# A change to a kernel

A Trainium2 kernel in raw Bass. Each change is traced through the code before it is run; then its result is given, and at the end why.

## The inputs

From the reference program:

~~~python
D_MODEL = 1024
BATCH = 1
SEQ = 512
DEPTH = 1
GRID_W = 64
CTX_LEN = 256
N_MIXERS = 4
D_FF = 4 * D_MODEL
N_MOD = 6
EPS = 1e-6
CONV_W = 3
HG_HEAD_DIM = 128
HG_HEADS = D_MODEL // HG_HEAD_DIM
HG_CHUNK = 32
S5_GROUP = 16
S5_GROUPS = D_MODEL // S5_GROUP
S5_STATE = 64
S5_DT_MIN = 1e-3
S5_DT_MAX = 1e-1
NA_HEADS = 16
NA_HEAD_DIM = D_MODEL // NA_HEADS
NA_ROWS = 8
NA_COLS = 16
NA_STRIP = 2 * NA_COLS
DEPTH_2 = 2
N_ATTN_HEADS = 8
HEAD_DIM = D_MODEL // 16
ATTN_DIM = N_ATTN_HEADS * HEAD_DIM
Q_BLOCK = 128
FORGET_BIAS_MEAN = 3.0
POOL_WINDOWS = (2, 4, 8, 16)
N_POOL_GROUPS = len(POOL_WINDOWS)
POOL_GROUP_DIM = D_MODEL // 8
POOL_DIM = N_POOL_GROUPS * POOL_GROUP_DIM
EVEN_IN_DIM = 3 * ATTN_DIM + N_ATTN_HEADS + POOL_DIM
EVEN_MIX_DIM = ATTN_DIM + POOL_DIM
CONV_DIM = D_MODEL
CONV_WIDTH = 31
D_FF_2 = 2816
FFN_CONV_WIDTH = 3
N_EVEN = (DEPTH_2 + 1) // 2
N_ODD = DEPTH_2 // 2
_drawn_inputs = setup_inputs
def setup_inputs(seed=0):
    out = dict(first_inputs(seed))
    for name, value in second_inputs(seed + 1).items():
        if name != "x":
            out[name + "_2"] = value
    return out
def setup_inputs(seed=0):
    import zlib
    import numpy as np
    out = dict(_drawn_inputs(seed))
    spreads = {}
    factors = {'norm_gains': 3.136,
     'even_q_norm_g_2': 6.268,
     'even_k_norm_g_2': 4.957,
     'odd_dw_b_2': 3.386,
     'odd_ln_b_2': 6.951,
     'ffn_conv_b_2': 3.341,
     'odd_norm_g_2': 3.405,
     'odd_ln_g_2': 3.218}
    for name, (base, spread) in spreads.items():
        noise = np.random.default_rng([zlib.crc32(name.encode()), seed]).standard_normal(out[name].shape)
        drawn = base * np.exp(spread * noise) if base else spread * noise
        out[name] = jnp.asarray(drawn.astype(out[name].dtype))
    for name, factor in factors.items():
        out[name] = (out[name] * factor).astype(out[name].dtype)
    return out
~~~

## The kernel

This version passes the check below. Parts that the changes do not touch are left out, as marked.

~~~python
from contextlib import ExitStack
import concourse.bass as bass
from concourse import mybir
F32 = mybir.dt.float32
F32R = mybir.dt.float32r
ALU = mybir.AluOpType
ACT = mybir.ActivationFunctionType
AX = mybir.AxisListType
ds = bass.ds
P = 128
T = 512
TB = T // P
D = 1024
DC = D // P
# ... lines 15 to 17 left out
HEADS, DH = 8, 64
# ... lines 19 to 22 left out
TAPS_PE = (0, 3, 4, 4, 4, 5, 9, 13)
TAPS_ADD = (10, 10, 10, 10, 10, 10, 9, 7)
TAPS_EARLY = 10
TAPS_DVE = tuple(TAPS - a - b for a, b in zip(TAPS_PE, TAPS_ADD))
# ... lines 27 to 29 left out
UW = 256
MASKED = 1e30
LN_EXP, SILU, SIGMOID = "natural_log_exp_and_others", "silu_and_others", "sigmoid_and_others"
U_SCIN, U_SCOUT, U_MLP = 0, 12, 16
U_EVEN = U_MLP + 32
U_EOUT = U_EVEN + 8
U_PW1 = U_EOUT + 4 + 34
# ... lines 37 to 40 left out
ROWS, TILE_ROWS = {}, []
for _names in ([("ada_b", 48), ("gains", 32), ("sc_conv", 24), ("c", 8)],
# ... lines 43 to 51 left out
    TILE_ROWS.append(_row)
VT = len(TILE_ROWS)
# ... lines 54 to 71 stand in the diff
EVEN_COLUMNS = (1544, 1800, 0, 512, 256, 768, 1024, 1280)
QK_TILES = (0, 1, 4, 5, 2, 3, 6, 7)
POOL_TILES = (0, 1, 4, 5)
S_BANKS, POOL_BANK = (0, 1, 2), 3
def program(nc, i, out):
    ctx = ExitStack()
    with ctx:
        base = (nc.sbuf_base + 63) // 64 * 64
        def at(name, kib, shape, dt=F32):
            return nc.alloc_sbuf_tensor_at(name, shape, dt, offset=base + int(kib * 1024))
        def sem(name):
            return ctx.enter_context(nc.semaphore(name))
        X = at("X", 0, [P, DC, T])
        XH = at("XH", 16, [P, DC, T], F32R)
        XL = at("XL", 32, [P, DC, T], F32R)
        OT = at("OT", 16, [P, TB, T])
# ... lines 88 to 93 stand in the diff
        RAW = at("RAW", 80, [P, 2, 8, UW])
        WH = at("WH", 96, [P, 2, 8, UW], F32R)
# ... lines 96 to 101 stand in the diff
        VCOL = at("VCOL", 145, [P, sum(TILE_ROWS)])
        MACC = at("MACC", 148.5, [P, 6 * D])
# ... lines 104 to 106 left out
        CV = at("CV", 148.5, [P, DC, T])
        ARAW = at("ARAW", 172.5, [P, 2, 8, UW])
        FRAW = at("FRAW", 172.5, [P, 8, P])
        FH = at("FH", 176.5, [P, 8, P], F32R)
        FL = at("FL", 180.5, [P, 8, P], F32R)
        DG = at("DG", 172.5, [P, 2, max(TAPS_PE), P])
# ... lines 113 to 119 left out
        PR = at("PR", 180.5, [P, 2, T])
        PT = at("PT", 188.5, [P, 2, T])
        TA = at("TA", 188.5, [P, 2, T])
        TF = at("TF", 192.5, [P, 2, T])
        POOLED = [at("POOLED0", 186.5, [P, T])] + [at(f"POOLED{g}", 192.5 + 2 * g, [P, T]) for g in (1, 2, 3)]
        CA = at("CA", 188.5, [8, 2, 256 + T])
        ZP = at("ZP", 196.5, [P, 2, 2 + T])
        R = at("R", 200.75, [P, T])
        SQ = at("SQ", 202.75, [P, T])
        IDENT = at("IDENT", 204.75, [P, P], F32R)
        ONES = at("ONES", 205.25, [P, P])
        BD = at("BD", 205.75, [P, P])
        MASK = at("MASK", 206.25, [P, P], F32R)
        small = at("small", 206.75, [P, 136])
        PS_ = ctx.enter_context(nc.psum_tensor("PSUM", [P, 8, T], F32))
        ST_BANK, COL_BANK = 4, 5
        TURN_BANKS, LAST_BANKS = (6, 7, 4, 5), (2, 3, 6, 7)
        TAP_BANKS, SUM_BANK, SQUARE_BANK = ((4, 5), (6, 7)), 4, 5
        def col(name, k=0, n=1):
            t, r = ROWS[name]
            return VCOL[:, ds(k + (TILE_COL[t] + r), n)] if not isinstance(k, int) else \
                VCOL[:, TILE_COL[t] + r + k:TILE_COL[t] + r + k + n]
        def sc_(k, n=1):
            return small[:, k:k + n]
# ... lines 144 to 157 stand in the diff
        s_sqp = sem("square_summed_by_pe")
        s_ss, s_ln, s_r = sem("channel_sum"), sem("ln_of_sum"), sem("rms_ready")
        sp_t, sp_y, sp_h = sem("split_scaled"), sem("split_shifted"), sem("split_hi")
# ... lines 161 to 163 left out
        c_z, c_t, c_y, c_g, c_h = (sem("gconv_" + x) for x in ("cv", "centre", "taps", "gated", "hi"))
# ... lines 165 to 183 left out
        n_c, n_t, n_a, n_h = (sem("ln_" + x) for x in ("centred", "scaled", "silu", "hi"))
        s_zero = sem("pads_cleared")
# ... lines 186 to 205 stand in the diff
                t, r = ROWS[name]
                sp.dma_start(VROW[r:r + n, t, :], ap).then_inc(s_vin if t else s_vin0, 16)
            def r128(ap):
                return ap.rearrange("(r p) -> r p", p=P)
            rows("c", r128(i["c"][0]), 8)
# ... lines 211 to 219 stand in the diff
            rows("ln_g", r128(i["odd_ln_g_2"][0]), 8)
            rows("ln_b", r128(i["odd_ln_b_2"][0]), 8)
            rows("ffn_norm", i["ffn_norm_g_2"].rearrange("g (r p) -> (g r) p", p=P), 16)
            rows("pool_scale", r128(i["even_pool_scale_2"][0]), 4)
            for name in ("q", "k"):
                t, r = ROWS[name + "_g"]
                for half in range(2):
                    sp.dma_start(VROW[r:r + 1, t, half * DH:half * DH + DH], i[f"even_{name}_norm_g_2"]
                                 ).then_inc(s_vin, 16)
# ... lines 229 to 231 left out
            for layer in range(2):
                for tap in range(3):
# ... lines 234 to 256 stand in the diff
                    for j in range(2):
                        load(it * 2 + (U_MLP + 8 * g + j), j, w_in, it * (2 * UW) + (g * D + j * UW))
                with sp.Fori(0, 2) as it:
# ... lines 260 to 276 left out
            def feed_forward(layer):
                up, down = wview("ffn_w_up_2", layer), wview("ffn_w_down_2", layer)
                u = U_FFN[layer]
                for first, steps, kn in GROUPS:
# ... lines 281 to 284 left out
                    with sp.Fori(0, 2) as it:
                        for j in range(2):
                            load(it * 2 + (u + j), j, down, it * (2 * UW) + j * UW, 2 * first, kn)
                    u += 4
            feed_forward(0)
# ... lines 290 to 296 stand in the diff
                for j in range(2):
                    load(it * 2 + (U_PW2 + j), j, pw2, it * (2 * UW) + j * UW)
            feed_forward(1)
            rows_out = out[0].rearrange("(b p) d -> p b d", p=P)
            for n in range(3):
                sp.wait_ge(s_yc, 2 * n + 4)
# ... lines 303 to 308 left out
        def _(pool):
# ... lines 310 to 377 left out
            add_scaled(7)
        @block.scalar
# ... lines 380 to 388 stand in the diff
                act.activation(WH[:, j, a:b, :], RAW[:, j, a:b, :], ACT.Copy).then_inc(s_hi, 1)
            def prep_late(u):
                hi_half(u, 1, 0)
                hi_half(u, 1, 1)
            def square(stat, m, src):
# ... lines 394 to 400 left out
                act.activation(TF[:, m % 2 if isinstance(m, int) else 0, :], src, ACT.Square).then_inc(s_sqr, 1)
            def m_at_least(m, n):
                return not isinstance(m, int) or m >= n
            def rms(stat, scale):
                act.wait_ge(s_ss, stat + 1)
# ... lines 406 to 418 stand in the diff
                    act.activation(XH[:, c, :], TA[:, c % 2, :], ACT.Copy, scale=col(gain, k + c)).then_inc(sp_h, 1)
            def split_unscaled(stat, c, gain, k):
                act.wait_ge(s_xu, 8 * stat + c + 1)
                act.activation(XH[:, c, :], X[:, c, :], ACT.Copy, scale=col(gain, k + c)).then_inc(sp_g, 1)
            act.wait_ge(s_ve, 1)
            act.activation(sc_(S_CS, 8), col("c", 0, 8), ACT.Silu).then_inc(s_cs, 1)
# ... lines 425 to 439 stand in the diff
                        n = 2 * step + c
# ... lines 441 to 447 stand in the diff
                        act.wait_ge(c_g, n + 1)
                        act.activation(HH[:, n, :], TA[:, c, :], ACT.Copy).then_inc(c_h, 1)
# ... lines 450 to 688 left out
            for n in range(3):
                for half in range(2):
                    turned_copy(2 * n + 2 + half, n)
        @block.vector
# ... lines 693 to 699 stand in the diff
                lo_half(u, 1, 0)
                lo_half(u, 1, 1)
            def clear_sum(stat):
                dve.memset(SQ[:, :], 0.0).then_inc(s_sqa, 1)
            def add_square(stat, m):
                dve.wait_ge(s_sqr, 8 * stat + m + 1)
                dve.wait_ge(s_sqa, 9 * summed_before(stat) + 1 + m)
                tt(SQ[:, :], SQ[:, :], TF[:, m % 2, :], ALU.add).then_inc(s_sqa, 1)
# ... lines 708 to 721 stand in the diff
                def scaled(c):
                    tt(TA[:, c % 2, :], X[:, c, :], R[:, :], ALU.mult).then_inc(sp_t, 1)
                scaled(0)
                scaled(1)
                for c in range(DC):
                    dve.wait_ge(sp_h, 8 * m + c + 1)
                    if gain is None:
                        tt(XL[:, c, :], TF[:, c % 2, :], XH[:, c, :].bitcast(F32), ALU.subtract).then_inc(s_x, 1)
                    else:
                        stt(XL[:, c, :], TA[:, c % 2, :], col(gain, k + c), XH[:, c, :].bitcast(F32), ALU.mult,
                            ALU.subtract).then_inc(s_x, 1)
                    if c + 2 < DC:
                        if gain is not None:
                            dve.wait_ge(s_x, (0, 8, 40)[m] + c + 1)
                        scaled(c + 2)
# ... lines 737 to 756 left out
            def residual_window(u, j, n, stat=None, dst=X, first=False, prep=True, gain=None, k=0):
                dve.wait_ge(s_mm, u + 1)
                for c in range(2):
                    d = dst[:, ds(n + c, 1), :] if not isinstance(n, int) else dst[:, n + c:n + c + 1, :]
                    src = PS_[:, 2 * j + c:2 * j + c + 1, :]
# ... lines 762 to 773 left out
                if prep and not (stat is not None and n == 6 and gain is None):
                    lo_half(u + 2, j, 0)
                    lo_half(u + 2, j, 1)
# ... lines 777 to 814 stand in the diff
                elif u % 3 == 1:
                    dve.wait_ge(s_ev, u)
                    for c in range(2):
                        tt(ZP[:, c, 1:T + 1], banks(j, c), TF[:, c, :], ALU.mult).then_inc(c_z, 1)
                    dve.wait_ge(c_z, 2 * step + 2)
                    dve.tensor_copy(sc_(S_DUMP), sc_(S_EPS)).then_inc(s_ev, 1)
                    for tap, off in ((0, 0), (2, 2)):
                        for c in range(2):
# ... lines 823 to 825 left out
                            else:
                                dve.wait_ge(c_y, 4 * step + c + 1)
                            stt(TA[:, c, :], ZP[:, c, off:off + T], col("sc_conv", 8 * tap + n), TA[:, c, :],
                                ALU.mult, ALU.add).then_inc(c_y, 1)
# ... lines 830 to 862 stand in the diff
                with dve.Fori(0, 2) as it:
                    for j in range(2):
                        u = it * 2 + (U_MLP + 8 * g + j)
                        dve.wait_ge(s_mm, u + 1)
# ... lines 867 to 1106 left out
            for b in range(TB):
                dve.wait_ge(s_yr, b + 1)
                tt(XROW[:, b, 3 * UW:D], PS_[:, LAST_BANKS[b], 0:UW], XROW[:, b, 3 * UW:D], ALU.add).then_inc(s_ya, 1)
# ... lines 1110 to 1120 stand in the diff
                    for c in range(2):
                        wh, wl = (w[:, j, k, c * P:c * P + P] for w in (WH, WL))
                        o = PS_[:, 2 * j + c, :]
                        pe.matmul(o, wh, mh[:, k, :], start=(k == 0), stop=False)
                        pe.matmul(o, wh, ml[:, k, :], start=False, stop=False)
                        mm = pe.matmul(o, wl, mh[:, k, :], start=False, stop=(k == kn - 1))
                mm.then_inc(s_mm, 1)
# ... lines 1128 to 1135 left out
            def keep_busy(n, bank=7):
                for _ in range(n):
                    pe.matmul(PS_[:, bank, :], IDENT[:, :].bitcast(F32), VCOL[:, 0:T], start=True, stop=True)
            def channel_sum(stat):
                pe.wait_ge(s_sqa, 9 * summed_before(stat) + 9)
                if stat:
                    pe.wait_ge(s_r, stat)
                pe.matmul(PS_[:, ST_BANK, :], ONES[:, :], SQ[:, :], start=True, stop=True).then_inc(s_ss, 1)
            def square_to_sum(stat, m):
                pe.wait_ge(s_sqr, 8 * stat + m + 1)
# ... lines 1146 to 1203 stand in the diff
            for g in range(4):
                x_units(U_MLP + 8 * g, 4, 8)
                h_units(U_MLP + 8 * g + 4, 4, 8 + 8 * g)
            keep_busy(2)
# ... lines 1208 to 1219 stand in the diff
                pe.matmul(o, FH[:, k, :], XL[:, k, :], start=False, stop=False)
                mm = pe.matmul(o, FL[:, k, :], XH[:, k, :], start=False, stop=(k == 7))
                if k == 7:
                    mm.then_inc(s_f, 1)
                for c in range(2):
                    wh, wl = (w[:, 0, k, c * P:c * P + P] for w in (WH, WL))
# ... lines 1226 to 1228 left out
                    mm = pe.matmul(o, wl, XH[:, k, :], start=False, stop=(k == 7))
# ... lines 1230 to 1234 left out
            for b in range(TB):
                mm = pe.matmul(PS_[:, ST_BANK, b:b + 1], R[0:1, b * P:b * P + P], ONES[0:1, 0:1], start=True, stop=True)
# ... lines 1237 to 1245 left out
                if p >= 3:
                    head_sums(2 * (p - 3))
# ... lines 1248 to 1254 stand in the diff
                        xh, xl = (x[:, k, b * P:b * P + P] for x in (XH, XL))
                        pe.matmul(o, xh, WH[:, j, k, :], start=(k == 0), stop=False)
                        pe.matmul(o, xl, WH[:, j, k, :], start=False, stop=False)
                        mm = pe.matmul(o, xh, WL[:, j, k, :], start=False, stop=(k == 7))
                mm.then_inc(s_mm, 1)
# ... lines 1260 to 1265 left out
            for s in range(4 * HEADS + 3):
# ... lines 1267 to 1287 left out
                if s >= 3:
# ... lines 1289 to 1292 left out
                    for b in range(k % 4 + 1):
                        mm = pe.matmul(PS_[:, 6 + k % 2, 0:DH], PT[:, k % 2, b * P:b * P + P],
# ... lines 1295 to 1302 left out
            def out_chunk(u, n):
                j = u % 2
                if n < 4:
                    k, xh, xl = 4 + n, HHP[:, POOL_TILES[n], :], HLP[:, POOL_TILES[n], :]
# ... lines 1307 to 1313 stand in the diff
                for c in range(2):
                    wh, wl = (w[:, j, k, c * P:c * P + P] for w in (WH, WL))
# ... lines 1316 to 1318 left out
                    mm = pe.matmul(o, wl, xh, start=False, stop=(n == 7))
# ... lines 1320 to 1331 left out
                for n in range(4, 8):
                    out_chunk(u, n)
# ... lines 1334 to 1339 stand in the diff
                    if first == 0:
                        product(u, 0, XH, XL, 8, s_x, 32 if layer == 0 else 56, (ST_F0, ST_F1)[layer])
                        product(u + 1, 1, XH, XL, 8, s_x, 32 if layer == 0 else 56)
                        x_units(u + 2, 2 * steps - 2, 32 if layer == 0 else 56)
# ... lines 1344 to 1351 stand in the diff
            def turned(nth, n):
                for half in range(2):
                    bank = TURN_BANKS[(nth + half) % 4]
                    for b in range(2):
                        for c in range(2):
                            tr = pe.transpose(PS_[:, bank, b * UW + c * P:b * UW + c * P + P],
                                              X[:, 2 * n + c, (2 * half + b) * P:(2 * half + b) * P + P], IDENT[:, :].bitcast(F32))
                    tr.then_inc(s_yt, 1)
# ... lines 1360 to 1367 stand in the diff
                pe.wait_ge(s_ev, u + 2)
# ... lines 1369 to 1375 stand in the diff
                        pe.wait_ge(s_yc, 4)
                        turned(6, 2)
# ... lines 1378 to 1380 left out
                    for k in range(kn):
# ... lines 1382 to 1384 left out
                        mm = pe.matmul(o, xh, WL[:, j, k, :], start=False, stop=(k == kn - 1))
# ... lines 1386 to 1390 left out
            def taps(n):
# ... lines 1392 to 1397 left out
                for k in range(TAPS_PE[n]):
                    pe.wait_ge(g_d, first + (k + 1))
                    tap = TAPS - TAPS_PE[n] + k
                    mm = pe.matmul(o, DG[:, n % 2, k, :], UPAD[:, n, tap:tap + T], start=(k == 0),
                                   stop=(n == 1 and k == TAPS_PE[n] - 1))
                if n >= 2:
                    mm = pe.matmul(o, MASK[:, :].bitcast(F32), CV[:, 0, :], start=False, stop=True)
                mm.then_inc(g_m, 1)
            def unit_with_taps(n):
                u, j = U_PW1 + n, n % 2
# ... lines 1408 to 1414 stand in the diff
                    for c in range(2):
                        wh, wl = (w[:, j, k, c * P:c * P + P] for w in (WH, WL))
# ... lines 1417 to 1419 left out
                        mm = pe.matmul(o, wl, XH[:, k, :], start=False, stop=(k == 7))
# ... lines 1421 to 1434 left out
            for n in range(POOL_SUMS + 1, DC):
                pe.wait_ge(g_x, n + 1)
                mm = pe.matmul(PS_[:, SUM_BANK, :], ONES[:, :], CV[:, n, :], start=False, stop=(n == DC - 1))
                if n == DC - 1:
                    mm.then_inc(n_1, 1)
                pe.wait_ge(n_q, n + 1)
                pe.matmul(PS_[:, SQUARE_BANK, :], ONES[:, :], TA[:, n % 2, :], start=False, stop=(n == DC - 1)
                          ).then_inc(n_s, 1)
# ... lines 1443 to 1449 stand in the diff
                        for j in units:
                            for c in range(2):
                                wh, wl = (w[:, j, k, c * P:c * P + P] for w in (WH, WL))
# ... lines 1453 to 1455 left out
                                mm = pe.matmul(o, wl, HH[:, k, :], start=False, stop=(k == 7))
# ... lines 1457 to 1482 left out
~~~

## The check

Each version is built for the chip and then run in the instruction-level simulator with its race detector on. The run must end, and the outputs must be finite and agree with the reference within bounds. A version can fail by a data race, a semaphore race, a deadlock, NaN or inf, wrong values, a read of memory that it has not written, or a refusal by the build. The simulator fills memory that was never written with NaN and refuses most reads of bytes that still belong to an earlier tile.

## Change 1, to the kernel above

~~~diff
--- before.py
+++ after.py
@@ -54,18 +54,20 @@
 TILE_COL = [sum(TILE_ROWS[:t]) for t in range(VT)]
 S_EPS, S_BF, S_CS, S_MOD, S_DUMP = 0, 1, 2, 10, 58
 S_MN, S_RS, S_RR = 112, 120, 128
-S_GS0, S_MG0, S_GS1, S_MG1, S_Q8, S_RT = 66, 74, 82, 90, 98, 100
+S_GS0, S_MG0, S_GS1, S_MG1, S_Q8, S_RT, S_B1 = 66, 74, 82, 90, 98, 100, 104
 ST_X0, ST_Y0, ST_X1, ST_Y1, ST_X2, ST_F0, ST_X3, ST_F1 = range(8)
-def summed(a):
-    return (a // 2 + 1, (a + 1) // 2) if a < 8 else (a - 3, 4)
-def window_mods(u):
-    first = 8 + u + (u + 2) // 3
-    return range(first, first + (2 if u % 3 == 0 else 1))
+FIRST = 3
+WINDOW_MODS = {2: (8,), 3: (9, 10), 4: (11,), 5: (12,), 6: (13, 14), 7: (15,), 8: (16,), 9: (17, 18), 10: (19,),
+               11: (20,), 12: (21,), 13: (22,), 14: (23,)}
+def halves(u, n):
+    return u * 2 + (n - 2 * FIRST)
+def pieces(i, u):
+    return FIRST * i + u + 1
 def scaled_tap(n, k):
     return sum(TAPS_ADD[:n]) + k
 def added_tap(n, k):
     return scaled_tap(n, k) - n - 1
-SUMMED_BY_PE = (ST_X1, ST_X2)
+SUMMED_BY_PE = (ST_X0, ST_X1, ST_X2)
 def summed_before(stat):
     return stat - sum(other < stat for other in SUMMED_BY_PE)
 ROOT_LATE = (ST_X2, ST_F0, ST_F1)
@@ -88,6 +90,9 @@
         HH = at("HH", 48, [P, 8, T], F32R)
         HL = at("HL", 64, [P, 8, T], F32R)
         VROW = at("VROW", 48, [P, VT, P])
+        RAW_3 = at("RAW_3", 56, [P, 8, UW])
+        WH_3 = at("WH_3", 64, [P, 8, UW], F32R)
+        WL_3 = at("WL_3", 72, [P, 8, UW], F32R)
         CR = at("CR", 48, [97, HEADS, T])
         UP = at("UP", 64, [P, 4, 16 + T])
         PA = at("PA", 72.5, [P, 2, 16 + T])
@@ -96,6 +101,7 @@
         WL = at("WL", 112, [P, 2, 8, UW], F32R)
         Y = at("Y", 128, [P, DC, T])
         XROW = at("XROW", 128, [P, TB, D])
+        ARAW_2 = at("ARAW_2", 128, [P, 2, 8, UW])
         QK = at("QK", 128, [P, 8, T])
         HHP = at("HHP", 128, [P, 8, T], F32R)
         UPAD = at("UPAD", 128, [P, DC, PADU + T])
@@ -144,14 +150,17 @@
         s_raw = [sem("unit_loaded_even"), sem("unit_loaded_odd")]
         s_gate = [sem("gate_columns_loaded_even"), sem("gate_columns_loaded_odd")]
         s_hi, s_lo = sem("half_unit_hi"), sem("half_unit_lo")
+        s_raw0 = [sem(f"first_pieces_loaded_{i}") for i in range(4)]
+        s_hi0, s_lo0 = sem("first_piece_hi"), sem("first_piece_lo")
         s_mm, s_ev = sem("unit_multiplied"), sem("unit_banks_emptied")
         s_x, s_h = sem("input_chunk_ready"), sem("hidden_chunk_ready")
         s_xin = sem("x_rows_loaded")
         s_vin0, s_vin, s_vin2 = sem("first_vectors_loaded"), sem("vectors_loaded"), sem("bf_loaded")
         s_const, s_const0 = sem("constants_ready"), sem("constants_cleared")
-        s_xt, s_xe, s_vt, s_ve = sem("x_turned"), sem("x_copied"), sem("vectors_turned"), sem("vectors_copied")
+        s_xt, s_vt, s_ve = sem("x_turned"), sem("vectors_turned"), sem("vectors_copied")
         s_cs, s_sm = sem("silu_c"), sem("small_vector_step")
         s_ar = [sem("mod_weights_even"), sem("mod_weights_odd")]
+        s_ar2 = [sem("mod_weights_2_scale"), sem("mod_weights_2_shift")]
         s_ad, s_as, s_ap = sem("mod_unit_summed"), sem("mod_step"), sem("mod_unit_multiplied")
         s_ac = sem("mod_columns")
         s_xu, s_sqr, s_sqa = sem("chunk_to_square"), sem("chunk_squared"), sem("square_sum_step")
@@ -186,20 +195,41 @@
         s_yt, s_out = sem("out_turned"), sem("out_stored")
         s_yc, s_yr, s_ya = sem("turned_columns_copied"), sem("last_rows_multiplied"), sem("last_rows_added")
         block = ctx.enter_context(nc.Block())
+        def first_unit(u, i):
+            k = slice(2 * i, 2 * i + 2)
+            if u < 2:
+                return RAW[:, u, k, :], WH[:, u, k, :], WL[:, u, k, :]
+            return RAW_3[:, k, :], WH_3[:, k, :], WL_3[:, k, :]
         def wview(name, layer=0):
             return i[name][layer].rearrange("(k p) n -> p k n", p=P)
         @block.sync
         def _(sp):
             def load(u, j, w, c0, k0=0, kn=8):
-                if not (isinstance(u, int) and u < 2):
-                    sp.wait_ge(s_lo, u * 2 - 2)
+                if isinstance(u, int) and u < FIRST + 2:
+                    sp.wait_ge(s_lo0, pieces(3, u % 2))
+                else:
+                    sp.wait_ge(s_lo, halves(u - 2, 2))
                 sp.dma_start(RAW[:, j, 0:kn, :], w[:, k0:k0 + kn, ds(c0, UW)]).then_inc(s_raw[j], 16)
             def load_mod(a):
-                if a in (3, 5, 7, 9):
-                    sp.wait_ge(s_ap, summed(a - 2)[1])
-                elif a >= 2:
-                    sp.wait_ge(s_ad, summed(a - 2)[0])
+                if a == 9:
+                    sp.wait_ge(s_ap, 3)
+                else:
+                    sp.wait_ge(s_ad, 3 if a == 8 else a - 5)
                 sp.dma_start(ARAW[:, a % 2], ada[:, :, a * UW:a * UW + UW]).then_inc(s_ar[a % 2], 16)
+            def load_first_mod(i, part):
+                a = (4 + i, i)[part]
+                if i == 1:
+                    sp.wait_ge(s_xt, DC)
+                elif i >= 2:
+                    sp.wait_ge((s_ad, s_ap)[part], i - 1)
+                dst, done = ((ARAW, s_ar), (ARAW_2, s_ar2))[i % 2]
+                sp.dma_start(dst[:, part], ada[:, :, a * UW:a * UW + UW]).then_inc(done[part], 16)
+            def load_first_pieces(i):
+                for u in range(FIRST):
+                    sp.dma_start(first_unit(u, i)[0], scin[:, 2 * i:2 * i + 2, order[u]:order[u] + UW]
+                                 ).then_inc(s_raw0[i], 16)
+            scin, scout = wview("sc_w_in"), wview("sc_w_out")
+            order = (D, 2 * D, 0)
             ada = wview("ada_w")
             x_rows = i["x"][0].rearrange("(b p) d -> p b d", p=P)
             def rows(name, ap, n):
@@ -211,9 +241,16 @@
             rows("ada_b", r128(i["ada_b"][0]), 48)
             rows("gains", i["norm_gains"][0].rearrange("g (r p) -> (g r) p", p=P), 32)
             rows("sc_conv", i["sc_conv"][0].rearrange("g (r p) -> (g r) p", p=P), 24)
-            load_mod(0)
-            load_mod(1)
+            load_first_mod(0, 0)
             sp.dma_start(XROW[:, :, :], x_rows).then_inc(s_xin, 16)
+            load_first_mod(0, 1)
+            load_first_pieces(0)
+            load_first_mod(1, 0)
+            load_first_mod(1, 1)
+            load_first_pieces(1)
+            load_first_mod(2, 0)
+            load_first_mod(2, 1)
+            load_first_pieces(2)
             rows("even_norm", r128(i["even_norm_g_2"][0]), 8)
             rows("odd_norm", r128(i["odd_norm_g_2"][0]), 8)
             rows("dw_b", r128(i["odd_dw_b_2"][0]), 8)
@@ -234,23 +271,20 @@
                     rows(f"fw{layer}{tap}", r128(i["ffn_conv_w_2"][layer, tap]), 2 * NG)
                 rows(f"fb{layer}", r128(i["ffn_conv_b_2"][layer]), 2 * NG)
             sp.dma_start(small[0:8, S_BF:S_BF + 1], i["even_b_f_2"].rearrange("a h -> h a")).then_inc(s_vin2, 16)
-            scin, scout = wview("sc_w_in"), wview("sc_w_out")
-            order = (D, 2 * D, 0)
-            load(0, 0, scin, order[0])
-            load(1, 1, scin, order[1])
-            for a in range(2, 8):
-                load_mod(a)
-            for u in range(2, 16):
+            load_first_mod(3, 0)
+            load_first_mod(3, 1)
+            load_first_pieces(3)
+            for u in range(FIRST, 16):
                 if u < 12:
                     load(u, u % 2, scin, order[u % 3] + u // 3 * UW)
                 else:
                     load(u, u % 2, scout, (u - 12) * UW)
-                if u < 4:
-                    load_mod(6 + u)
-                else:
-                    for a in window_mods(u - 4):
-                        if a + 2 < 24:
-                            load_mod(a + 2)
+                if u == FIRST + 1:
+                    load_mod(8)
+                    load_mod(9)
+                for a in WINDOW_MODS.get(u - 4, ()):
+                    load_mod(a + 2)
+            load_mod(23)
             w_in, w_out = wview("mlp_w_in"), wview("mlp_w_out")
             for g in range(4):
                 with sp.Fori(0, 2) as it:
@@ -290,7 +324,7 @@
             pw1, pw2 = wview("odd_w_pw1_2"), wview("odd_w_pw2_2")
             pw1 = pw1.rearrange("p k (h n) -> p k h n", h=2)
             for n in range(DC):
-                sp.wait_ge(s_lo, (U_PW1 + n) * 2 - 2)
+                sp.wait_ge(s_lo, halves(U_PW1 + n - 2, 2))
                 sp.dma_start(RAW[:, n % 2, :, 0:P], pw1[:, :, 0, n * P:n * P + P]).then_inc(s_raw[n % 2], 16)
                 sp.dma_start(RAW[:, n % 2, :, P:UW], pw1[:, :, 1, n * P:n * P + P]).then_inc(s_gate[n % 2], 16)
             with sp.Fori(0, 2) as it:
@@ -380,9 +414,8 @@
         def _(act):
             def hi_half(u, j, half, kn=8):
                 if half == 0:
-                    if not (isinstance(u, int) and u < 2):
-                        act.wait_ge(s_mm, u - 1)
-                    act.wait_ge(s_raw[j], (u - j) * 8 + 16)
+                    act.wait_ge(s_mm, u - 1)
+                    act.wait_ge(s_raw[j], u * 8 - (16, 8)[j])
                     if isinstance(u, int) and U_PW1 <= u < U_PW2:
                         act.wait_ge(s_gate[j], (u - U_PW1 - j) * 8 + 16)
                 a, b = (0, 4) if half == 0 else (4, kn)
@@ -406,13 +439,18 @@
                 act.activation(R[:, :], PS_[:, ST_BANK, :], ACT.Ln, bias=sc_(S_EPS), scale=scale).then_inc(s_ln, 1)
                 act.wait_ge(s_ln, stat + 1)
                 act.activation(R[:, :], R[:, :], ACT.Exp, scale=-0.5).then_inc(s_r, 1)
-            def split_shift(m, gs, sh):
-                for c in range(DC):
+            def split_shift(m, gs, sh, chunks=range(DC)):
+                for c in chunks:
                     act.wait_ge(sp_t, 8 * m + c + 1)
                     act.activation(TF[:, c % 2, :], TA[:, c % 2, :], ACT.Identity, scale=sc_(gs + c),
                                    bias=sc_(sh + c)).then_inc(sp_y, 1)
                     act.wait_ge(sp_y, 8 * m + c + 1)
                     act.activation(XH[:, c, :], TF[:, c % 2, :], ACT.Copy).then_inc(sp_h, 1)
+            def first_hi(i):
+                for u in range(FIRST):
+                    raw, hi, lo = first_unit(u, i)
+                    act.wait_ge(s_raw0[i], 16 * FIRST)
+                    act.activation(hi, raw, ACT.Copy).then_inc(s_hi0, 1)
             def split(m, gain, k):
                 for c in range(DC):
                     act.wait_ge(sp_t, 8 * m + c + 1)
@@ -425,15 +463,17 @@
             act.preload_act_table_set(LN_EXP)
             for c in range(DC):
                 square(ST_X0, c, X[:, c, :])
+            first_hi(0)
             act.wait_ge(s_const, 1)
             rms(ST_X0, 1.0 / D)
-            for u in range(2):
-                hi_half(u, u, 0)
-                hi_half(u, u, 1)
-            act.wait_ge(s_sm, 3)
-            split_shift(0, S_GS0, S_MOD)
+            for i in range(4):
+                act.wait_ge(s_sm, 3 * i + 4)
+                split_shift(0, S_GS0, S_MOD, (2 * i, 2 * i + 1))
+                if i < 3:
+                    first_hi(i + 1)
             for u in range(12):
-                hi_half(u + 2, u % 2, 0)
+                if u:
+                    hi_half(u + 2, u % 2, 0)
                 step = u // 3
                 if u % 3 == 1:
                     for c in range(2):
@@ -441,7 +481,10 @@
                         act.wait_ge(c_z, n + 1)
                         act.activation(TA[:, c, :], ZP[:, c, 1:T + 1], ACT.Copy, scale=col("sc_conv", 8 + n)
                                        ).then_inc(c_t, 1)
-                hi_half(u + 2, u % 2, 1)
+                if u:
+                    hi_half(u + 2, u % 2, 1)
+                if u == 2:
+                    act.wait_ge(s_vt, VT)
                 if u % 3 == 2:
                     for c in range(2):
                         n = 2 * step + c
@@ -693,7 +736,7 @@
         def _(dve):
             tt, stt = dve.tensor_tensor, dve.scalar_tensor_tensor
             def lo_half(u, j, half, kn=8):
-                dve.wait_ge(s_hi, u * 2 + (half + 1))
+                dve.wait_ge(s_hi, halves(u, half + 1))
                 a, b = (0, 4) if half == 0 else (4, kn)
                 tt(WL[:, j, a:b, :], RAW[:, j, a:b, :], WH[:, j, a:b, :].bitcast(F32), ALU.subtract).then_inc(s_lo, 1)
             def prep_late(u):
@@ -708,14 +751,21 @@
             def banks(j, c):
                 return PS_[:, 2 * j + c, :]
             def mod_unit(a):
-                dve.wait_ge(s_ar[a % 2], 16 * (a // 2 + 1))
+                i = a - 4
+                if i in (1, 3):
+                    src, landed, n = ARAW_2[:, 0], s_ar2[0], i // 2 + 1
+                elif i < 4:
+                    src, landed, n = ARAW[:, 0], s_ar[0], i // 2 + 1
+                else:
+                    src, landed, n = ARAW[:, a % 2], s_ar[a % 2], a // 2 - 1
+                dve.wait_ge(landed, 16 * n)
                 dst = MACC[:, a * UW:a * UW + UW]
                 for k in range(8):
-                    w, s = ARAW[:, a % 2, k, :], sc_(S_CS + k)
+                    w, s = src[:, k, :], sc_(S_CS + k)
                     if k == 0:
                         dve.tensor_scalar(dst, w, s, None, ALU.mult).then_inc(s_as, 1)
                         continue
-                    dve.wait_ge(s_as, 7 * (summed(a)[0] - 1) + k)
+                    dve.wait_ge(s_as, 7 * i + k)
                     stt(dst, w, s, dst, ALU.mult, ALU.add).then_inc(s_as if k < 7 else s_ad, 1)
             def split(m, gs=None, gain=None, k=0):
                 dve.wait_ge(s_r, (ST_X0, ST_X1, ST_X3)[m] + 1)
@@ -777,38 +827,53 @@
                 if stat is not None and gain is None:
                     add_square(stat, n)
                     add_square(stat, n + 1)
-            for t in range(VT):
+            def turned_vectors(t):
                 n = TILE_ROWS[t]
                 dve.wait_ge(s_vt, t + 1)
-                dve.tensor_copy(VCOL[:, TILE_COL[t]:TILE_COL[t] + n], PS_[:, 6 + t % 2, 0:n]).then_inc(s_ve, 1)
-                if t == 0:
-                    dve.wait_ge(s_const, 7)
-                    clear_sum(ST_X0)
-                    dve.wait_ge(s_cs, 1)
-                    mod_unit(0)
-                    for c in range(DC):
-                        dve.wait_ge(s_xt, c + 1)
-                        dve.tensor_copy(X[:, c, :], PS_[:, c % 4, :]).then_inc(s_xe, 1)
-                        dve.wait_ge(s_xe, c + 1)
-                        dve.tensor_copy(sc_(S_DUMP), sc_(S_EPS)).then_inc(s_xu, 1)
-                        if c >= 1:
-                            add_square(ST_X0, c - 1)
-                    add_square(ST_X0, DC - 1)
-            for a in (2, 4, 6):
-                mod_unit(a)
-            for u in range(2):
-                lo_half(u, u, 0)
-                lo_half(u, u, 1)
-            dve.wait_ge(s_ac, 1)
-            tt(sc_(S_MOD, 16), PS_[:, COL_BANK, 0:16], col("ada_b", 0, 16), ALU.add).then_inc(s_sm, 1)
-            dve.wait_ge(s_sm, 1)
+                dve.tensor_copy(VCOL[:, TILE_COL[t]:TILE_COL[t] + n], PS_[:, 4 + t % 2, 0:n]).then_inc(s_ve, 1)
+            def scaled_x(c):
+                tt(TA[:, c % 2, :], X[:, c, :], R[:, :], ALU.mult).then_inc(sp_t, 1)
+            def first_lo(i):
+                for u in range(FIRST):
+                    raw, hi, lo = first_unit(u, i)
+                    dve.wait_ge(s_hi0, pieces(i, u))
+                    tt(lo, raw, hi.bitcast(F32), ALU.subtract).then_inc(s_lo0, 1)
+            turned_vectors(0)
+            dve.wait_ge(s_const, 7)
+            dve.wait_ge(s_ve, 1)
+            dve.tensor_scalar(sc_(S_B1, 8), col("ada_b", 8, 8), 1.0, None, ALU.add).then_inc(s_sm, 1)
+            dve.wait_ge(s_cs, 1)
+            mod_unit(4)
+            for c in range(DC):
+                dve.wait_ge(s_xt, c + 1)
+                dve.tensor_copy(X[:, c, :], PS_[:, c % 4, :]).then_inc(s_xu, 1)
+            first_lo(0)
+            dve.wait_ge(s_r, ST_X0 + 1)
+            scaled_x(0)
+            scaled_x(1)
+            for i in range(4):
+                dve.wait_ge(s_ap, i + 1)
+                dve.wait_ge(s_ac, i + 1)
+                for n in (2 * i, 2 * i + 1):
+                    dve.tensor_scalar(sc_(S_GS0 + n), PS_[:, COL_BANK, 8 + n:9 + n], sc_(S_B1 + n), col("gains", n),
+                                      ALU.add, ALU.mult).then_inc(s_sm, 1)
+                tt(sc_(S_MOD + 2 * i, 2), PS_[:, COL_BANK, 2 * i:2 * i + 2], col("ada_b", 2 * i, 2), ALU.add).then_inc(s_sm, 1)
+                for c in (2 * i, 2 * i + 1):
+                    dve.wait_ge(sp_h, c + 1)
+                    tt(XL[:, c, :], TF[:, c % 2, :], XH[:, c, :].bitcast(F32), ALU.subtract).then_inc(s_x, 1)
+                if i < 3:
+                    scaled_x(2 * i + 2)
+                    scaled_x(2 * i + 3)
+                    mod_unit(5 + i)
+                    first_lo(i + 1)
+            for t in range(1, VT):
+                turned_vectors(t)
             dve.wait_ge(s_ve, VT)
-            stt(sc_(S_GS0, 8), sc_(S_MOD + 8, 8), 1.0, col("gains", 0, 8), ALU.add, ALU.mult).then_inc(s_sm, 1)
             dve.tensor_scalar(sc_(S_Q8), col("q_g"), -DH ** -0.5, None, ALU.mult).then_inc(s_sm, 1)
-            split(0)
             for u in range(12):
                 step, j = u // 3, u % 2
                 dve.wait_ge(s_mm, u + 1)
+                bank = 6 if u == 2 else 2 * j
                 if u % 3 == 0:
                     dve.tensor_copy(TF[:, 0, :], banks(j, 0))
                     dve.tensor_copy(TF[:, 1, :], banks(j, 1)).then_inc(s_ev, 1)
@@ -830,33 +895,36 @@
                 else:
                     for c in range(2):
                         dve.wait_ge(c_y, 4 * step + 3 + c)
-                        tt(TA[:, c, :], banks(j, c), TA[:, c, :], ALU.mult).then_inc(c_g, 1)
+                        tt(TA[:, c, :], PS_[:, bank + c, :], TA[:, c, :], ALU.mult).then_inc(c_g, 1)
                     dve.wait_ge(c_g, 2 * step + 2)
                     dve.tensor_copy(sc_(S_DUMP), sc_(S_EPS)).then_inc(s_ev, 1)
-                lo_half(u + 2, j, 0)
-                lo_half(u + 2, j, 1)
+                if u:
+                    lo_half(u + 2, j, 0)
+                    lo_half(u + 2, j, 1)
                 if u % 3 == 2:
                     for c in range(2):
                         n = 2 * step + c
                         dve.wait_ge(c_h, n + 1)
                         tt(HL[:, n, :], TA[:, c, :], HH[:, n, :].bitcast(F32), ALU.subtract).then_inc(s_h, 1)
-                for a in window_mods(u):
+                for a in WINDOW_MODS.get(u, ()):
                     mod_unit(a)
             clear_sum(ST_Y0)
             for u in range(12, 16):
                 residual_window(u, u % 2, 2 * (u - 12), ST_Y0, Y, first=True)
-            dve.wait_ge(s_ac, 2)
+                for a in WINDOW_MODS.get(u, ()):
+                    mod_unit(a)
+            dve.wait_ge(s_ac, 5)
             tt(sc_(S_MOD + 16, 8), PS_[:, COL_BANK, 16:24], col("ada_b", 16, 8), ALU.add).then_inc(s_sm, 1)
-            dve.wait_ge(s_sm, 4)
+            dve.wait_ge(s_sm, 15)
             tt(sc_(S_MG0, 8), sc_(S_MOD + 16, 8), col("gains", 8, 8), ALU.mult).then_inc(s_sm, 1)
-            dve.wait_ge(s_sm, 5)
+            dve.wait_ge(s_sm, 16)
             post_norm(ST_Y0, 0, S_MG0)
-            dve.wait_ge(s_ac, 3)
+            dve.wait_ge(s_ac, 6)
             tt(sc_(S_MOD + 24, 24), PS_[:, COL_BANK, 24:48], col("ada_b", 24, 24), ALU.add).then_inc(s_sm, 1)
-            dve.wait_ge(s_sm, 6)
+            dve.wait_ge(s_sm, 17)
             stt(sc_(S_GS1, 8), sc_(S_MOD + 32, 8), 1.0, col("gains", 16, 8), ALU.add, ALU.mult).then_inc(s_sm, 1)
             tt(sc_(S_MG1, 8), sc_(S_MOD + 40, 8), col("gains", 24, 8), ALU.mult).then_inc(s_sm, 1)
-            dve.wait_ge(s_sm, 8)
+            dve.wait_ge(s_sm, 19)
             split(1)
             prep_late(U_MLP + 1)
             for g in range(4):
@@ -1110,11 +1178,10 @@
         @block.tensor
         def _(pe):
             def product(u, j, mh, ml, kn=8, ready=None, base_=0, stat=None):
-                if not (isinstance(u, int) and u < 2):
-                    pe.wait_ge(s_ev, u - 1)
+                pe.wait_ge(s_ev, u - 1)
                 for k in range(kn):
                     if k == 0 or k == 4:
-                        pe.wait_ge(s_lo, u * 2 + (k // 4 + 1))
+                        pe.wait_ge(s_lo, halves(u, k // 4 + 1))
                     pe.wait_ge(ready, base_ + k + 1)
                     if stat is not None and k == 5:
                         channel_sum(stat)
@@ -1146,58 +1213,93 @@
                 pe.matmul(PS_[:, ST_BANK, :], ONES[:, :], TF[:, m % 2, :], start=(m == 0), stop=(m == DC - 1)
                           ).then_inc(s_sqp if m < DC - 1 else s_ss, 1)
             def channel_sum_of_squares(stat):
-                pe.wait_ge(s_r, stat)
+                if stat:
+                    pe.wait_ge(s_r, stat)
                 for m in range(DC):
                     square_to_sum(stat, m)
-            def mod_product(a):
-                pe.wait_ge(s_ar[a % 2], 16 * (a // 2 + 1))
-                pe.wait_ge(s_cs, 1)
-                for n in range(2):
-                    for k in range(8):
-                        mm = pe.matmul(PS_[:, COL_BANK, 2 * a + n:2 * a + n + 1], ARAW[:, a % 2, k, n * P:n * P + P],
-                                       sc_(S_CS + k), start=(k == 0), stop=(k == 7))
-                mm.then_inc(s_ap, 1)
+            def shift_products(i, first, last):
+                src, landed = ((ARAW, s_ar), (ARAW_2, s_ar2))[i % 2]
+                if first == 0:
+                    pe.wait_ge(landed[1], 16 * (i // 2 + 1))
+                    pe.wait_ge(s_cs, 1)
+                for step in range(first, last):
+                    n, k = step // 8, step % 8
+                    mm = pe.matmul(PS_[:, COL_BANK, 2 * i + n:2 * i + n + 1], src[:, 1, k, n * P:n * P + P],
+                                   sc_(S_CS + k), start=(k == 0), stop=(k == 7))
+                if last == 16:
+                    mm.then_inc(s_ap, 1)
             def mod_columns(n0, n1):
                 for n in range(n0, n1):
                     mm = pe.matmul(PS_[:, COL_BANK, n:n + 1], MACC[:, n * P:n * P + P], ONES[:, 0:1], start=True, stop=True)
                 mm.then_inc(s_ac, 1)
+            def scale_columns(i):
+                pe.wait_ge(s_ad, i + 1)
+                mod_columns(8 + 2 * i, 10 + 2 * i)
+            def turn_vectors(t):
+                n = TILE_ROWS[t]
+                if t >= 2:
+                    pe.wait_ge(s_ve, t - 1)
+                pe.transpose(PS_[:, 4 + t % 2, 0:n], VROW[0:n, t, :], IDENT[0:n, 0:n].bitcast(F32)).then_inc(s_vt, 1)
+            def first_product(u, k):
+                raw, hi, lo = first_unit(u, k // 2)
+                mm = None
+                for c in range(2):
+                    wh, wl = (w[:, k % 2, c * P:c * P + P] for w in (hi, lo))
+                    o = PS_[:, (0, 2, 6)[u] + c, :]
+                    pe.matmul(o, wh, XH[:, k, :], start=(k == 0), stop=False)
+                    pe.matmul(o, wh, XL[:, k, :], start=False, stop=False)
+                    mm = pe.matmul(o, wl, XH[:, k, :], start=False, stop=(k == 7))
+                return mm
             pe.wait_ge(s_const, 7)
             pe.wait_ge(s_vin0, 16 * 4)
-            for t in range(VT):
-                n = TILE_ROWS[t]
-                if t == 1:
-                    pe.wait_ge(s_vin, 16 * (7 + 4 + 2 + 8))
-                if t >= 2:
-                    pe.wait_ge(s_ve, t - 1)
-                pe.transpose(PS_[:, 6 + t % 2, 0:n], VROW[0:n, t, :], IDENT[0:n, 0:n].bitcast(F32)).then_inc(s_vt, 1)
-                if t == 0:
-                    pe.wait_ge(s_xin, 16)
-                    for c in range(DC):
-                        if c >= 4:
-                            pe.wait_ge(s_xe, c - 3)
-                        for b in range(TB):
-                            tr = pe.transpose(PS_[:, c % 4, b * P:b * P + P], XROW[:, b, c * P:c * P + P], IDENT[:, :].bitcast(F32))
-                        tr.then_inc(s_xt, 1)
-                    mod_product(1)
-                    channel_sum(ST_X0)
-            for a in (3, 5, 7):
-                mod_product(a)
-            pe.wait_ge(s_ad, 4)
-            for n in (0, 1, 4, 5, 8, 9, 12, 13):
-                mm = pe.matmul(PS_[:, COL_BANK, n:n + 1], MACC[:, n * P:n * P + P], ONES[:, 0:1], start=True, stop=True)
-            mm.then_inc(s_ac, 1)
-            pe.wait_ge(s_xe, 8)
-            pe.wait_ge(s_ve, VT)
-            keep_busy(2)
-            for u in range(12):
+            turn_vectors(0)
+            for _ in range(18):
+                pe.matmul(PS_[:, 7, 0:P], IDENT[:, :].bitcast(F32), IDENT[:, :].bitcast(F32), start=True, stop=True)
+            pe.wait_ge(s_xin, 16)
+            for c in range(DC):
+                if c >= 4:
+                    pe.wait_ge(s_xu, c - 3)
+                for b in range(TB):
+                    tr = pe.transpose(PS_[:, c % 4, b * P:b * P + P], XROW[:, b, c * P:c * P + P],
+                                      IDENT[:, :].bitcast(F32))
+                tr.then_inc(s_xt, 1)
+            pe.wait_ge(s_ve, 1)
+            for m in range(DC):
+                square_to_sum(ST_X0, m)
+                shift_products(0, 2 * m, 2 * m + 2)
+            scale_columns(0)
+            for i in range(4):
+                pe.wait_ge(s_x, 2 * i + 1)
+                if i < 3:
+                    for u in range(FIRST):
+                        pe.wait_ge(s_lo0, pieces(i, u))
+                        first_product(u, 2 * i)
+                        shift_products(i + 1, (0, 6, 11)[u], (6, 11, 16)[u])
+                    scale_columns(i + 1)
+                    pe.wait_ge(s_x, 2 * i + 2)
+                    for u in range(FIRST):
+                        first_product(u, 2 * i + 1)
+                else:
+                    for u in range(FIRST):
+                        pe.wait_ge(s_lo0, pieces(i, u))
+                        first_product(u, 6)
+                        pe.wait_ge(s_x, 8)
+                        first_product(u, 7).then_inc(s_mm, 1)
+                        if u == 0:
+                            pe.wait_ge(s_vin, 16 * (7 + 4 + 2 + 8))
+                            pe.wait_ge(s_sm, 13)
+                            pe.wait_ge(s_r, ST_X0 + 1)
+                            for t in range(1, VT):
+                                turn_vectors(t)
+            for u in range(FIRST, 12):
                 product(u, u % 2, XH, XL, 8, s_x, 0)
             for u in range(12, 16):
                 product(u, u % 2, HH, HL, 8, s_h, 0)
             pe.wait_ge(s_ad, 20)
-            pe.wait_ge(s_sm, 1)
+            pe.wait_ge(s_sm, 13)
             mod_columns(16, 24)
             channel_sum(ST_Y0)
-            pe.wait_ge(s_sm, 4)
+            pe.wait_ge(s_sm, 15)
             mod_columns(24, 48)
             channel_sum_of_squares(ST_X1)
             keep_busy(4)
@@ -1208,12 +1310,12 @@
             channel_sum(ST_Y1)
             keep_busy(3)
             pe.wait_ge(s_fl, 1)
-            pe.wait_ge(s_sm, 6)
+            pe.wait_ge(s_sm, 17)
             pe.wait_ge(s_r, ST_X2)
             pe.wait_ge(s_ev, U_EVEN - 1)
             for k in range(8):
                 if k == 0 or k == 4:
-                    pe.wait_ge(s_lo, U_EVEN * 2 + (k // 4 + 1))
+                    pe.wait_ge(s_lo, halves(U_EVEN, k // 4 + 1))
                 pe.wait_ge(s_x, 16 + k + 1)
                 o = PS_[:, COL_BANK, :]
                 pe.matmul(o, FH[:, k, :], XH[:, k, :], start=(k == 0), stop=False)
@@ -1248,7 +1350,7 @@
             for j in range(2):
                 u = U_EVEN + 6 + j
                 pe.wait_ge(s_ev, u - 1)
-                pe.wait_ge(s_lo, 2 * u + 2)
+                pe.wait_ge(s_lo, halves(u, 2))
                 for b in range(TB):
                     o = PS_[:, 2 * j + b // 2, b % 2 * UW:b % 2 * UW + UW]
                     for k in range(8):
@@ -1307,7 +1409,7 @@
                 else:
                     k, xh, xl = n - 4, HH[:, n - 4, :], HL[:, n - 4, :]
                 if n == 0:
-                    pe.wait_ge(s_lo, 2 * u + 2)
+                    pe.wait_ge(s_lo, halves(u, 2))
                     if u >= U_EOUT + 2:
                         pe.wait_ge(s_ev, u - 1)
                 pe.wait_ge(s_x, 24 + n + 1)
@@ -1334,6 +1436,21 @@
             for u in (U_EOUT + 2, U_EOUT + 3):
                 for n in range(8):
                     out_chunk(u, n)
+            def first_two(u, base_, kn):
+                for k0, k1, j in ((0, 4, 0), (0, 4, 1), (4, kn, 0), (4, kn, 1)):
+                    if k0 == 0:
+                        pe.wait_ge(s_ev, u + j - 1)
+                    pe.wait_ge(s_lo, halves(u + j, k0 // 4 + 1))
+                    for k in range(k0, k1):
+                        pe.wait_ge(s_h, base_ + k + 1)
+                        for c in range(2):
+                            wh, wl = (w[:, j, k, c * P:c * P + P] for w in (WH, WL))
+                            o = PS_[:, 2 * j + c, :]
+                            pe.matmul(o, wh, HH[:, k, :], start=(k == 0), stop=False)
+                            pe.matmul(o, wh, HL[:, k, :], start=False, stop=False)
+                            mm = pe.matmul(o, wl, HH[:, k, :], start=False, stop=(k == kn - 1))
+                    if k1 == kn:
+                        mm.then_inc(s_mm, 1)
             def feed_forward(layer):
                 u, h = U_FFN[layer], 40 + 22 * layer
                 for first, steps, kn in GROUPS:
@@ -1344,8 +1461,12 @@
                     else:
                         x_units(u, 2 * steps, 32 if layer == 0 else 56)
                     u += 2 * steps
-                    if layer == 0 or first + steps < 11:
+                    if first + steps < 11:
                         h_units(u, 4, h + 2 * first, kn)
+                    elif layer == 0:
+                        first_two(u, h + 2 * first, kn)
+                        product(u + 2, 0, HH, HL, kn, s_h, h + 2 * first)
+                        product(u + 3, 1, HH, HL, kn, s_h, h + 2 * first)
                     else:
                         last_columns(u, h + 2 * first, kn)
                     u += 4
@@ -1360,8 +1481,7 @@
             def last_columns(u, base_, kn):
                 pe.wait_ge(s_ev, u - 6)
                 turned(0, 3)
-                product(u, u % 2, HH, HL, kn, s_h, base_)
-                product(u + 1, (u + 1) % 2, HH, HL, kn, s_h, base_)
+                first_two(u, base_, kn)
                 pe.wait_ge(s_ev, u + 1)
                 turned(2, 0)
                 product(u + 2, u % 2, HH, HL, kn, s_h, base_)
@@ -1369,7 +1489,7 @@
                 pe.wait_ge(s_yc, 2)
                 turned(4, 1)
                 j = (u + 3) % 2
-                pe.wait_ge(s_lo, (u + 3) * 2 + 2)
+                pe.wait_ge(s_lo, halves(u + 3, 2))
                 for b in range(TB):
                     if b == 2:
                         pe.wait_ge(s_ev, u + 3)
@@ -1408,7 +1528,7 @@
                 pe.wait_ge(s_ev, u - 1)
                 for k in range(8):
                     if k == 0 or k == 4:
-                        pe.wait_ge(s_lo, u * 2 + (k // 4 + 1))
+                        pe.wait_ge(s_lo, halves(u, k // 4 + 1))
                     if k == 4 and n >= 2:
                         taps(n - 1)
                     pe.wait_ge(s_x, 40 + k + 1)
@@ -1443,7 +1563,7 @@
             def two_units(u, base_):
                 pe.wait_ge(s_ev, u)
                 for j in range(2):
-                    pe.wait_ge(s_lo, (u + j) * 2 + 2)
+                    pe.wait_ge(s_lo, halves(u + j, 2))
                 for first, last, units in ((0, 5, (0, 1)), (5, 8, (0,)), (5, 8, (1,))):
                     for k in range(first, last):
                         pe.wait_ge(s_x, base_ + k + 1)
~~~

### Trace

1. Hunks in diff order.
 - Constants: `S_B1` = 104, `FIRST`, `WINDOW_MODS`, `halves`, `pieces`. `ST_X0` joins `SUMMED_BY_PE`.
 - Buffers: `RAW_3`, `WH_3`, `WL_3` at 56, 64, 72 KiB; `ARAW_2` at 128 KiB.
 - Semaphores: `s_raw0`, `s_hi0`, `s_lo0`, `s_ar2` added; `s_xe` dropped.
 - Sync: units 0 to 2 load as four pieces; modulation loads are reordered.
 - Scalar: `hi_half` counts, `split_shift` in pairs, `first_hi`, a wait on `s_vt`.
 - Vector: `mod_unit` sources, interleaved start, new `s_sm` and `s_ac` counts.
 - Tensor: shift columns by matmul, squares of `ST_X0` on PE, `first_product` into banks 0-3, 6, 7; vectors turned in banks 4, 5; `first_two`.

2. New bytes. `VCOL` has 3.5 KiB before `MACC`, so at most 896 columns. `VROW` takes 0.5 KiB per tile, and its eight tiles end at 52 KiB, below `RAW_3` at 56. `HH` covers 48-64: its first write follows `if u == 2: act.wait_ge(s_vt, VT)`, so `VROW` has been read. `HH[:, 4..7]` over `RAW_3` and `HL` over `WH_3`/`WL_3` are written only after the vector engine saw `s_mm` >= 3, when unit 2 is done. `ARAW_2` is 2*8*256*4 = 16 KiB, exactly `XROW`. Its first load waits `s_xt` >= 8, all transposes. `Y` overwrites it in window 12, after `s_ap` 4 and `s_ad` 4. `S_B1` occupies 104-111, below `S_MN`.

3. Is a name shadowed? `i` is the input dict, but the functions with a parameter `i` use only `ada`, `scin` and buffers. The `for i` loops are in the scalar, vector and tensor closures, whose printed lines never index inputs. `scin` and `order` are set before the first call.

4. Unit counts. Unit 3: `halves(3,1)` = 1, `s_raw[1]` >= 24-8 = 16. Unit 4: `s_raw[0]` >= 32-16 = 16. Unit 5: 32. Each equals the loads of that parity. `load(3)` waits `s_lo0` >= 11, piece 3 of unit 1; `load(4)` waits 10, unit 0; `load(5)` waits `s_lo` >= 2. `hi_half(3)` waits `s_mm` >= 2, so `WH[:, 1]` is free. No offset is wrong.

5. Modulation units. Unit a is the i = a-4th; its k-th step waits `s_as` >= 7i+k, matching seven increments per unit. Landings on `s_ar[0]`: 4, 6, 8 give 16, 32, 48. `s_ar[1]`: 1's slot sees shift 0, shift 2, then 9 at 48. `a // 2 - 1` gives 3 for both 8 and 9, 4 for 10. `s_ar2` gives 16, 32. Reloads: `load_first_mod(2, 0)` waits `s_ad` 1, `(2, 1)` waits `s_ap` 1; a=8 waits `s_ad` 3, a=9 waits `s_ap` 3, a=10 waits `s_ad` 5 (unit 8). A wait on the full 16 multiple precedes each next DMA on that semaphore, so no partial count is mixed.

6. Can the sync queue block? At u=6 it loads 10, needing unit 8 of window 2; `raw` 5 and 6 are already issued. At u=10 it loads 15 and 16, needing window 6. After u=15, `load_mod(23)` needs `s_ad` 18, unit 21, window 12; unit 16's load then needs `halves(14,2)` = 24, also window 12, and window 14 consumes it. Mods 8 to 23 are 16 units, plus four makes `s_ad` 20, as PE waits. No cycle.

7. Start, i=0. PE transposes use banks 0-3; c=4 waits `s_xu` 1. Tile 0 is in bank 4, and squares start there after `s_ve` 1. `first_lo(0)` needs `first_hi(0)`, which follows the squares; neither needs R. Then `rms`. The vector engine waits `s_ap` 1 and `s_ac` 1 and writes GS0 (2) and MOD (1): `s_sm` = 1+3 = 4, what ACT waits. Last trip: 13.

8. Does PE write bank 5 while the vector engine reads it? PE's `shift_products(i + 1, ...)` follows `pe.wait_ge(s_x, 2 * i + 1)`. That increment follows `sp_h`, which follows `s_sm` 3i+4, after all three PSUM reads. Ordered.

9. Do accumulation groups break? In bank 5 a column runs k 0..7 before the next `start`; slices 0-6, 6-11, 11-16 have only other banks between them. `scale_columns` follows a closed group. `first_product` has one group per bank. The 18 warm matmuls in bank 7 precede unit 2 on the same engine, and MATMULs complete in order.

10. Trips. At i=0 PE produces `s_ap` 2 and `s_ac` 2 before it waits `s_x` 2; `s_ad` 2 comes from `mod_unit(5)`, which waits its DMA and its own earlier `s_as` steps. At i=1 the same gives `s_x` 3. At i=3 no further shift is needed; PE waits `s_lo0` 10, `s_x` 8. `load_first_mod(3, 1)` needs `s_ap` 2 from trip 0. No wait closes on itself.

11. TA and TF reuse. `scaled_x(2i+2)` follows both `sp_h` waits, so ACT is done with TA. ACT writes TF after `sp_t` of a later vector instruction than the XL subtraction; the vector queue is strict FIFO, and `split` with `gain` None makes the same handover.

12. `S_B1` is read without `s_sm` 1. The Trainium skill warns that a same-engine read-after-write needs a semaphore or an intervening op. Here `mod_unit(4)` puts eight instructions between, and `dve.wait_ge(s_ac, i + 1)` comes back through PE from `s_ad` 1, raised by a later instruction on that FIFO. Closed for stale data.

13. Turning late vectors: t=1 into bank 5 after `s_sm` 13, all reads done; t=2 into bank 4 after `s_r` 1; t=3 waits `s_ve` 2. Later `mod_columns(16, 24)` waits `s_ad` 20, past all copies. `s_sm` goes 14 (Q8), 15, 16, 17, 18, 19 as waited; `s_ac` 5, 6.

14. Values: (psum + (b+1)) * gain equals the old `(mod + 1) * gain`; columns 8+2i match a = 4+i. The operands are [P,1] fp32 with one PSUM input, legal.

15. Window 2 reads banks 6, 7 (`bank = 6`); product 3 in banks 2, 3 waits `s_ev` 2. `summed_before(ST_Y0)` = 0, fitting one `clear_sum` first. ACT's `square` waits are in lines left out; PE adds seven `s_sqp` and one `s_ss` for `ST_X0`.

16. `first_two`: j=1 waits `s_ev` u and `halves(u+1, 1)`, both from window u-1, not from `s_mm` u+1. `product(u + 2, 0, ...)` needs u even: U_EVEN = 48, so the FFN starts are even. `kn` in `GROUPS` is not printed; eleven steps suggest 6 for the last, so `k1 == kn` is met once per unit.

17. No fault was found. Riskiest new access: PE writing bank 5 beside the vector reads, closed by `pe.wait_ge(s_x, 2 * i + 1)`. The residual doubt is the unseen `square` waits and the semaphore total. The forecast is a pass.

Verdict before the run: it passes the check (chance of passing: 82 in 100).

### Result

The version passed the check. It also gave the right result on a Trainium2 chip.

## Why change 1 passed

A near version failed with a semaphore race:

~~~text
SemaphoreRace: Activation (I-1370) waits for semaphore $106 first_pieces_loaded >= 48, which can be met by SP (I-116) (incremented it to 16), SP (I-117) (incremented it to 32), SP (I-118) (incremented it to 48) and also by SP (I-123) (incremented it to 64), SP (I-124) (incremented it to 80), SP (I-125) (incremented it to 96): on hardware the wait may pass after either.
~~~

From that version to this one:

~~~diff
--- before.py
+++ after.py
@@ -151,5 +151,6 @@
         s_gate = [sem("gate_columns_loaded_even"), sem("gate_columns_loaded_odd")]
         s_hi, s_lo = sem("half_unit_hi"), sem("half_unit_lo")
-        s_raw0, s_hi0, s_lo0 = sem("first_pieces_loaded"), sem("first_piece_hi"), sem("first_piece_lo")
+        s_raw0 = [sem(f"first_pieces_loaded_{i}") for i in range(4)]
+        s_hi0, s_lo0 = sem("first_piece_hi"), sem("first_piece_lo")
         s_mm, s_ev = sem("unit_multiplied"), sem("unit_banks_emptied")
         s_x, s_h = sem("input_chunk_ready"), sem("hidden_chunk_ready")
@@ -226,5 +227,6 @@
             def load_first_pieces(i):
                 for u in range(FIRST):
-                    sp.dma_start(first_unit(u, i)[0], scin[:, 2 * i:2 * i + 2, order[u]:order[u] + UW]).then_inc(s_raw0, 16)
+                    sp.dma_start(first_unit(u, i)[0], scin[:, 2 * i:2 * i + 2, order[u]:order[u] + UW]
+                                 ).then_inc(s_raw0[i], 16)
             scin, scout = wview("sc_w_in"), wview("sc_w_out")
             order = (D, 2 * D, 0)
@@ -448,5 +450,5 @@
                 for u in range(FIRST):
                     raw, hi, lo = first_unit(u, i)
-                    act.wait_ge(s_raw0, 16 * FIRST * (i + 1))
+                    act.wait_ge(s_raw0[i], 16 * FIRST)
                     act.activation(hi, raw, ACT.Copy).then_inc(s_hi0, 1)
             def split(m, gain, k):
~~~

The fragile place is the arrival of the first weight pieces. The sync queue issues three DMAs for piece 0. Only `sp.wait_ge(s_xt, DC)` in `load_first_mod(1, 0)` and `load_first_mod(1, 1)` stands before the three of piece 1. That wait follows the transposes of x and says nothing about whether piece 0 has landed or whether the scalar engine has passed its wait for it.

The near version counted all pieces on one `s_raw0` and waited `16 * FIRST * (i + 1)`, which is 48 for piece 0. The message says that SP I-116 to I-118 can meet this, and also I-123 to I-125, which raise the count to 96. The Trainium skill's DMA page gives the rule: each transfer adds up to sixteen separate increments, and a later transfer's early ones can fill an earlier one's count. `first_hi(0)` could then read `RAW` or `RAW_3` before its bytes land. The near version on a chip: not run.

Here `s_raw0[i]` receives only the three DMAs of piece `i`, 48 in all, and `act.wait_ge(s_raw0[i], 16 * FIRST)` asks for the full total, so only all three landings satisfy it. The pieces fill disjoint chunks and need no reload wait among themselves.

The trace in hindsight. The forecast was right. The pass rested on steps 4 to 10, whose unit, modulation and small-vector counts recount correctly: `s_sm` runs 4 to 13 in threes, `s_ad` ends at 20. Step 5 applied the right test to `s_ar` and `s_ar2`: no next DMA before the full count is waited for. That test was never made for `s_raw0`, which step 1 only lists, although its DMAs do run ahead of the waiting engine. The riskiest access named in step 17, bank 5, is indeed closed by `s_x`. Step 15 left the `square` waits open and step 16 guessed at `GROUPS`; the pass settles both for the simulator, and the right chip result agrees.

To carry over. When a load is split into pieces issued ahead, check for each DMA semaphore whether a later piece can be issued both before the earlier one has fully landed and before the consumer has passed its wait for it; if it can, give each piece its own semaphore, waited to its full total, or let the wait ask for the total of all pieces on that semaphore, or hold the later piece until the earlier one's full count has been waited for.
